# A change to a kernel

A Trainium2 kernel in Tile. Each change is traced through the code before it is run; then its result is given, and at the end why.

## The inputs

From the reference program:

~~~python
D_MODEL = 1024
BATCH = 1
SEQ = 512
DEPTH = 2
CHUNK = 64
EPS = 1e-6
A_HEADS = 4
A_WIDTH = D_MODEL
A_HEAD_DIM = A_WIDTH // A_HEADS
CONV_WIDTH = 4
B_HEADS = 8
B_WIDTH = D_MODEL
B_HEAD_DIM = B_WIDTH // B_HEADS
SB_BLOCK = 128
POOL_WINDOWS = (2, 4, 8, 16)
C_GROUPS = len(POOL_WINDOWS)
C_WIDTH = 2 * D_MODEL
C_GROUP_DIM = C_WIDTH // C_GROUPS
N_EVEN = (DEPTH + 1) // 2
N_ODD = DEPTH // 2
EVEN_SPLITS = [A_WIDTH] * 5 + [A_HEADS] * 2 + [B_WIDTH] * 4
EVEN_IN = sum(EVEN_SPLITS)
EVEN_OUT = A_WIDTH + B_WIDTH
ODD_IN = 2 * C_WIDTH
DEPTH_2 = 1
HQ_A = 8
HKV_A = 2
DH_A = 64
WINDOW = 128
BLOCK_A = 128
H_B = 4
DK_B = 128
DV_B = 256
GK_RANK = 16
GATE_NORMALIZER = 16.0
CHUNK_B = 64
SUB_B = 16
D_FF = 2816
CONV_W = 3
QA_W = HQ_A * DH_A
KVA_W = HKV_A * DH_A
QKB_W = H_B * DK_B
VB_W = H_B * DV_B
SPLITS = (QA_W, KVA_W, KVA_W, QKB_W, QKB_W, VB_W, VB_W, GK_RANK, D_MODEL, D_MODEL)
IN_W = QA_W + 2 * KVA_W + 2 * QKB_W + 2 * VB_W + GK_RANK + 2 * D_MODEL
def setup_inputs(seed=0):
    out = dict(first_inputs(seed))
    for name, value in second_inputs(seed + 1).items():
        if name != "x":
            out[name + "_2"] = value
    return out
def setup_inputs(seed=0):
    import zlib
    import numpy as np
    out = dict(_drawn_inputs(seed))
    spreads = {}
    factors = {'bias_i': 200.0,
     'head_norm_g': 3.841,
     'q_norm_g_2': 8.0,
     'k_norm_g_2': 8.0,
     'sinks_2': 200.0,
     'b_gk_2': 6.998,
     'gla_norm_g_2': 6.047,
     'conv_b_2': 8.0,
     'ln_ffn_g_2': 3.463}
    for name, (base, spread) in spreads.items():
        noise = np.random.default_rng([zlib.crc32(name.encode()), seed]).standard_normal(out[name].shape)
        drawn = base * np.exp(spread * noise) if base else spread * noise
        out[name] = jnp.asarray(drawn.astype(out[name].dtype))
    for name, factor in factors.items():
        out[name] = (out[name] * factor).astype(out[name].dtype)
    return out
~~~

## The kernel

This version passes the check below. Parts that the changes do not touch are left out, as marked.

~~~python
from collections import deque
from contextlib import ExitStack
import concourse.bass as bass
import concourse.tile as tile
from concourse import mybir
from concourse.masks import make_identity
from concourse._compat import with_exitstack
F32 = mybir.dt.float32
F32R = mybir.dt.float32r
BF16 = mybir.dt.bfloat16
U8 = mybir.dt.uint8
AF = mybir.ActivationFunctionType
ALU = mybir.AluOpType
AX = mybir.AxisListType
P = 128
T = 512
NT = 4
DM = 1024
KD = 8
EPS = 1e-6
NEG = -1.0e30
SLOTW = 528
PAD = 16
WINDOWS = (2, 4, 8, 16)
LEVELS = (64, 32, 16, 8, 4, 2, 1)
DFF = 2816
NFH = 11
MANUAL = False
NSLOTS = 44
NRAW = 3
NW = 4
@with_exitstack
def kernel_body(
    ctx: ExitStack,
    tc: tile.TileContext,
    x_d, pre_norm_g, post_norm_g, w_in_ab, conv_qk, bias_i, bias_f, head_norm_g, w_out_ab, w_in_c,
    pool_w, pool_scale, w_out_c, ln_mix_g, w_in_2, q_norm_g, k_norm_g, sinks, w_gk_up,
    b_gk, gla_norm_g, w_branch_a, w_branch_b, w_out_2, ln_ffn_g, w_ffn_in, conv_w,
    conv_b, w_ffn_out,
    out_d,
    stages=6,
):
    nc = tc.nc
    if MANUAL:
        ctx.enter_context(tc.manual_schedule())
    cp = ctx.enter_context(tc.tile_pool(name="cp", bufs=1))
    sb = ctx.enter_context(tc.tile_pool(name="sb", bufs=1))
    pp = ctx.enter_context(tc.tile_pool(name="pp", bufs=1, space=bass.MemoryType.PSUM))
    uid = [0]
    def nm(s):
        uid[0] += 1
        return f"{s}_{uid[0]}"
    def slot(s="s"):
        return sb.tile([P, SLOTW], F32, tag="slot", bufs=NSLOTS, name=nm(s))
    def accb():
        return pp.tile([P, T], F32, tag="acc", bufs=4, name=nm("acc"))
    def attb():
        return pp.tile([P, T], F32, tag="att", bufs=4, name=nm("att"))
    def small(w=8):
        return sb.tile([P, 40], F32, tag="small", bufs=12, name=nm("sm"))[:, :w]
    def R(ap):
        return ap.bitcast(F32R)
    def F(ap):
        return ap.bitcast(F32)
    def v4(ap, n=4):
        return ap.rearrange("p (a b) -> p a b", a=n)
    aset = [None, None]
    SETS = {AF.Exp: "le", AF.Ln: "le", AF.Sigmoid: "sig", AF.Silu: "silu", AF.Sqrt: "sqrt"}
    def act(out, in_, func, **kw):
        r = nc.scalar.activation(out, in_, func, **kw)
        if func in SETS:
            aset[0] = SETS[func]
        aset[1] = r
        return r
    def lnexp(after=None):
        if aset[0] == "le":
            return
        aset[0] = "le"
        with tc.issue_after((after or aset[1]).ins):
            nc.scalar.preload_act_table_set("natural_log_exp_and_others")
    tt = nc.vector.tensor_tensor
    stt = nc.vector.scalar_tensor_tensor
    ts_ = nc.vector.tensor_scalar
    mm = nc.tensor.matmul
    eps_c = cp.tile([P, 1], F32, tag="eps", name="eps_c")
    nc.vector.memset(eps_c, EPS)
    nc.scalar.preload_act_table_set("sqrt_and_others")
    ident = cp.tile([P, P], F32, tag="ident", name="ident")
    make_identity(nc, ident)
    def bcast_g(row_ap, eng=None):
        g = sb.tile([P, DM], F32, tag="gb", bufs=2, name=nm("gb"))
        (eng or nc.gpsimd).dma_start(g, row_ap.partition_broadcast(P))
        return g
    xs = [cp.tile([P, DM], F32, tag=f"x{i}", name=f"x{i}") for i in range(NT)]
    def load_x(i, eng):
        eng.dma_start(xs[i], x_d[0, i * P : (i + 1) * P, :])
    load_x(0, nc.sync)
    g_pre0 = bcast_g(pre_norm_g[0], nc.scalar)
    load_x(1, nc.sync)
    load_x(2, nc.scalar)
    load_x(3, nc.sync)
    junk = cp.tile([P, T], BF16, tag="junk", name="junk")
    col_of = {}
    cols = cp.tile([P, 3 * P], F32, tag="cols", name="cols")
    C = {}
    def col(name, j=0):
        c = col_of[name] + j
        return cols[:, c : c + 1]
    def load_consts():
        C["wg_raw"] = wg_raw = slot("wg_raw")
        nc.gpsimd.memset(wg_raw[:, 0 : 8 * 64], 0.0)
        wgv = wg_raw[:, 0 : 8 * 64].rearrange("p (k c) -> p k c", k=8)
        with nc.allow_non_contiguous_dma(reason="gate columns"):
            nc.sync.dma_start(wgv[:, :, 0:4], w_in_ab[0, :, 5120:5124].rearrange("(k p) c -> p k c", p=P))
            nc.sync.dma_start(wgv[:, :, 32:36], w_in_ab[0, :, 5124:5128].rearrange("(k p) c -> p k c", p=P))
        C["gbias"] = gbias = cp.tile([64, 1], F32, tag="gbias", name="gbias")
# ... lines 117 to 129 left out
        groups, cur, used = [], [], 0
        for name, ap, n in row_specs:
            if used + n > P:
                groups.append((cur, used))
                cur, used = [], 0
            cur.append((name, ap, n, used))
            used += n
        groups.append((cur, used))
        for gi, (lst, used) in enumerate(groups):
            rt = slot("rows")
            for name, ap, n, off in lst:
                col_of[name] = gi * P + off
                if name == "qn":
                    for r_, src in ((0, q_norm_g), (1, k_norm_g)):
                        for d_ in range(2):
                            nc.sync.dma_start(rt[off + r_ : off + r_ + 1, d_ * 64 : (d_ + 1) * 64], src)
                else:
                    nc.sync.dma_start(rt[off : off + n, 0:P], ap)
            pt = attb()
            nc.tensor.transpose(pt[:, :used], rt[:used, 0:P], ident[:used, :used])
            nc.vector.tensor_copy(cols[:, gi * P : gi * P + used], pt[:, :used])
        c = col_of["qn"]
        nc.vector.tensor_scalar(cols[:, c : c + 1], cols[:, c : c + 1], 0.125, None, ALU.mult)
        C["ones_c"] = ones_c = cp.tile([P, 1], F32, tag="ones", name="ones_c")
        nc.gpsimd.memset(ones_c, 1.0)
        C["negtri"] = negtri = cp.tile([P, P], F32, tag="negtri", name="negtri")
        nc.gpsimd.memset(negtri, -1.0)
        nc.gpsimd.affine_select(negtri, negtri, pattern=[[-1, P]], compare_op=ALU.is_gt, fill=0.0, base=0, channel_multiplier=1)
        C["negones"] = negones = cp.tile([P, P], F32, tag="negones", name="negones")
        nc.gpsimd.memset(negones, -1.0)
        C["triu"] = triu = cp.tile([P, P], F32, tag="triu", name="triu")
        nc.gpsimd.memset(triu, 1.0 / 16.0)
        nc.gpsimd.affine_select(triu, triu, pattern=[[1, P]], compare_op=ALU.is_ge, fill=0.0, base=0, channel_multiplier=-1)
        C["sel4"] = sel4 = slot("sel4")[:4, :T]
        nc.gpsimd.memset(sel4, 1.0)
        nc.gpsimd.affine_select(
            sel4.rearrange("p (a b) -> p a b", a=4), sel4.rearrange("p (a b) -> p a b", a=4),
            pattern=[[-1, 4], [0, P]], compare_op=ALU.is_equal, fill=0.0, base=0, channel_multiplier=1,
        )
    items = []
    bg = deque()
    pend = []
    def add(src, kt, cw, fn, pump=1):
        items.append((src, kt, cw, fn, pump))
    def pump(n=1):
        while n > 0 and bg:
            try:
                next(bg[0])
                n -= 1
            except StopIteration:
                bg.popleft()
    state = {"dma": 0, "split": 0, "n": 0, "free": NW}
    raws, splits = {}, {}
    anchor = []
    def do_dma():
        n = state["dma"]
        if n < len(items):
            src, kt, cw, fn, _ = items[n]
            if src is None:
                raws[n] = None
                state["dma"] += 1
                return
            raw = sb.tile([P, 1024], F32, tag="raw", bufs=NRAW, name=nm("raw"))
            rv = raw[:, : kt * cw].rearrange("p (k c) -> p k c", k=kt)
            nc.sync.dma_start(rv, src)
            raws[n] = raw
        state["dma"] += 1
    def do_split():
        n = state["split"]
        if n < len(items):
            if n >= state["dma"]:
                do_dma()
            src, kt, cw, fn, _ = items[n]
            raw = raws.pop(n)
            if raw is None:
                splits[n] = (None, None)
                state["split"] += 1
                return
            w = kt * cw
            wh = sb.tile([P, 1024], F32R, tag="wh", bufs=NW, name=nm("wh"))
            wl = sb.tile([P, 1024], F32R, tag="wl", bufs=NW, name=nm("wl"))
# ... lines 211 to 238 left out
    def split_ahead(lim):
        while state["split"] < min(len(items), lim) and state["free"] > 0:
            do_split()
    def mm3(ps, ah, al, bh, bl, start, stop):
        mm(ps, ah, bh, start=start, stop=False)
        mm(ps, ah, bl, start=False, stop=False)
        mm(ps, al, bh, start=False, stop=stop)
    def fm_src(W, r0, kt, c0, cw=P):
        return W[r0 : r0 + kt * P, c0 : c0 + cw].rearrange("(k p) c -> p k c", p=P)
    def mm_fm(ps, wh, wl, c0, xk, t0=0, t1=T):
        n = len(xk)
        for k in range(n):
            xh, xl = xk[k]
            mm3(ps[:, t0:t1], wh[:, k, c0 : c0 + P], wl[:, k, c0 : c0 + P], xh[:, t0:t1], xl[:, t0:t1], k == 0, k == n - 1)
    def add_fm(W, c0, xk, evac, pump_n=1):
        def fn(wh, wl):
            ps = accb()
            mm_fm(ps, wh, wl, 0, xk())
            evac(ps)
        add(fm_src(W, 0, KD, c0), KD, P, fn, pump_n)
    def add_fm_first(W, specs, xk):
        held = []
# ... lines 261 to 278 left out
        for j, (c0, evac) in enumerate(specs):
            add(fm_src(W, 0, KD, c0), KD, P, make(j, evac), 0)
    def run_pend():
        while pend:
            pend.pop(0)()
    def add_tm256(W, c0, xk, evac, pump_n=1, use_pend=False):
        held = []
        def f0(wh, wl):
            held.append((wh, wl))
            return 0
        def f1(wh, wl):
            held.append((wh, wl))
            x = xk()
            for b in range(2):
                ps = v4(accb(), 2)
                for j in range(2):
                    i = 2 * b + j
                    if use_pend and i == 3:
                        run_pend()
                    for k in range(KD):
                        h_, l_ = held[k // 4]
                        xh, xl = x[k]
                        sl = slice(i * P, (i + 1) * P)
                        mm3(ps[:, j, :], xh[:, sl], xl[:, sl], h_[:, k % 4, :], l_[:, k % 4, :], k == 0, k == KD - 1)
                evac(b, ps)
            return 2
        add(fm_src(W, 0, 4, c0, 256), 4, 256, f0, 0 if use_pend else pump_n)
        add(fm_src(W, 512, 4, c0, 256), 4, 256, f1, pump_n)
    def add_proj_tm(W, r0, kt, xk, half_cb, tail_cb=None, pump_n=1):
        chunks = [(k, min(2, kt - k)) for k in range(0, kt, 2)]
        nlast = 2
        for half in range(2):
            st = {}
            held = []
            def make(ci, half=half, st=st, held=held):
                k0, kn = chunks[ci]
                def go(i, wh, wl, k0, kn):
                    x = xk()
                    for k in range(kn):
                        xh, xl = x[k0 + k]
                        sl = slice(i * P, (i + 1) * P)
                        mm3(st["ps"][i], xh[:, sl], xl[:, sl], wh[:, k, :], wl[:, k, :], k0 + k == 0, k0 + k == kt - 1)
                def fn(wh, wl):
                    if ci == 0:
                        st["ps"] = [None] * NT
                    if ci < len(chunks) - nlast:
                        for i in range(NT):
                            if ci == 0:
                                st["ps"][i] = accb()
                            go(i, wh, wl, k0, kn)
                        return
                    held.append((wh, wl, k0, kn))
                    if ci == len(chunks) - 1:
                        for i in range(NT):
                            for h_ in held:
                                go(i, *h_)
                            half_cb(i, half, st["ps"][i])
                            if half == 1 and tail_cb is not None:
                                run_pend()
                                pend.append(tail_cb(i))
                        return len(held)
                    return 0
                return fn
            for ci, (k0, kn) in enumerate(chunks):
                add(
                    W[r0 + k0 * P : r0 + (k0 + kn) * P, half * 512 : half * 512 + 512].rearrange("(k p) c -> p k c", p=P),
                    kn, 512, make(ci), pump_n,
                )
    hT = {}
    def new_hT():
        h_ = sb.tile([P, KD, T], F32R, tag="hTh", bufs=1, name=nm("hTh"))
        l_ = sb.tile([P, KD, T], F32R, tag="hTl", bufs=1, name=nm("hTl"))
        hT["h"], hT["l"] = h_, l_
        hT["k"] = [(h_[:, k, :], l_[:, k, :]) for k in range(KD)]
    def hk():
        return hT["k"]
    def rstd(dst, ss, n):
        act(dst, ss, AF.Sqrt, bias=eps_c, scale=1.0 / n)
        nc.vector.reciprocal(dst, dst)
    def rstd_le(dst, ss, n, w):
        v, t_ = small(w), small(w)
        ts_(v, ss, 1.0 / n, EPS, ALU.mult, ALU.add)
        lnexp()
        act(t_, v, AF.Ln)
        act(dst, t_, AF.Exp, scale=-0.5)
        tt(t_, dst, dst, ALU.mult)
        tt(t_, t_, v, ALU.mult)
        ts_(t_, t_, -0.5, 1.5, ALU.mult, ALU.add)
        tt(dst, dst, t_, ALU.mult)
    def norm_tile(i, g):
        ss = small(1)
        xn = sb.tile([P, DM], F32, tag="xn", bufs=2, name=nm("xn"))
        act(xn, xs[i], AF.Square, accum_out=ss)
        rs = small(1)
        rstd(rs, ss, DM)
        stt(xn, xs[i], rs, g, ALU.mult, ALU.mult)
        def turn():
            if i == 0:
                new_hT()
            for b in range(2):
                pt = attb()
                for k in range(4):
                    nc.tensor.transpose(pt[:, k * P : (k + 1) * P], xn[:, (4 * b + k) * P : (4 * b + k + 1) * P], ident)
                hd = hT["h"][:, 4 * b : 4 * b + 4, i * P : (i + 1) * P]
                ld = hT["l"][:, 4 * b : 4 * b + 4, i * P : (i + 1) * P]
                last = act(hd, v4(pt), AF.Copy)
                tt(ld, v4(pt), F(hd), ALU.subtract)
            return last
        return turn
    def silu_all(lst):
        sg_ = []
        for a in lst:
            s = slot("sgm")
            last = act(s[:, :T], a[:, :T], AF.Sigmoid)
            sg_.append(s)
        lnexp(last)
        for a, s in zip(lst, sg_):
            tt(a[:, :T], a[:, :T], s[:, :T], ALU.mult)
    def split_fm(src, scale=None, hi=None):
        h_, l_ = slot("yh"), slot("yl")
        hv, lv = R(h_[:, :T]), R(l_[:, :T])
        if scale is None:
            act(hv, src, AF.Copy)
            tt(lv, src, F(hv), ALU.subtract)
        else:
            act(hv, src, AF.Copy, scale=scale)
            stt(lv, src, scale, F(hv), ALU.mult, ALU.subtract)
        return hv, lv
    def post_norm_cbs(g_post, g_next):
        ssq = {}
        yg = {}
        def half_cb(i, half, ps):
            if half == 0:
                ssq[i] = small(2)
                yg[i] = []
            act(junk[:, :T], ps, AF.Square, accum_out=ssq[i][:, half : half + 1])
            y = slot("yg")
            tt(y[:, :T], ps, g_post()[:, half * T : (half + 1) * T], ALU.mult)
            yg[i].append(y)
        def tail_cb(i):
            ss = small(1)
            tt(ss, ssq[i][:, 0:1], ssq[i][:, 1:2], ALU.add)
            rs = small(1)
            rstd(rs, ss, DM)
            for half in range(2):
                sl = slice(half * T, (half + 1) * T)
                stt(xs[i][:, sl], yg[i][half][:, :T], rs, xs[i][:, sl], ALU.mult, ALU.add)
            return norm_tile(i, g_next())
        return half_cb, tail_cb
    def resid_cbs(g_next):
        def half_cb(i, half, ps):
            sl = slice(half * T, (half + 1) * T)
            tt(xs[i][:, sl], ps, xs[i][:, sl], ALU.add)
        def tail_cb(i):
            return norm_tile(i, g_next())
        return half_cb, tail_cb
    gt = {}
    def layer_even():
        W = w_in_ab[0]
# ... lines 438 to 443 left out
        def gates(wh, wl):
            wgh = sb.tile([P, 1024], F32R, tag="wh", bufs=NW, name="wgh")
            wgl = sb.tile([P, 1024], F32R, tag="wl", bufs=NW, name="wgl")
            act(wgh[:, :512], C["wg_raw"][:, :512], AF.Copy)
            tt(wgl[:, :512], C["wg_raw"][:, :512], F(wgh[:, :512]), ALU.subtract)
            gps = accb()
            for k in range(KD):
                xh, xl = hk()[k]
                mm3(gps[:64, :], wgh[:, k * 64 : (k + 1) * 64], wgl[:, k * 64 : (k + 1) * 64], xh, xl, k == 0, k == KD - 1)
            G, a_, b_ = slot("G"), slot("ga"), slot("gb_")
            Gv, av, bv = G[:64, :T], a_[:64, :T], b_[:64, :T]
            act(Gv, gps[:64, :], AF.Identity, bias=C["gbias"])
            lnexp(act(av, Gv, AF.Abs))
            act(av, av, AF.Exp, scale=-1.0)
            act(av, av, AF.Ln, bias=1.0)
            stt(av, Gv, 0.0, av, ALU.min, ALU.subtract)
            onesr = slot("onesr")
            nc.gpsimd.memset(onesr[:64, :T], 1.0)
            nc.vector.tensor_tensor_scan(bv, onesr[:64, :T], av, 0.0, ALU.mult, ALU.add)
            B4, C4 = slot("B4"), slot("C4")
            C["M4"] = M4 = slot("M4")[:4, :T]
# ... lines 465 to 478 left out
        def conv(ps, m):
            a = slot("cv")
            act(a[:, :T], ps, AF.Copy, scale=col("conv_qk", 3 * 16 + m))
            for k in range(3):
                s = 3 - k
                stt(a[:, s:T], ps[:, : T - s], col("conv_qk", k * 16 + m), a[:, s:T], ALU.mult, ALU.add)
            return a
        def mlstm_items(h):
            q, k, v, o, z = [], [], [], [], []
            def conv_to(lst, m):
                return lambda ps: lst.append(conv(ps, m))
            def to_tm(lst, func):
                def ev(b, ps):
                    s = slot("tm")
                    act(v4(s[:, :T], 2), ps, func)
                    lst.append(s)
                return ev
            def conv_last(ps):
                k.append(conv(ps, 8 + 2 * h + 1))
                silu_all(q + k)
# ... lines 499 to 525 left out
            def rest():
                hx = [slot("hx"), slot("hx")]
                ss = small(4)
                for i in range(NT):
                    ps = attb()
                    for s in range(i + 1):
                        mm(ps[:, :256], sc[s][:, (i - s) * P : (i - s + 1) * P], v[s // 2][:, (s % 2) * 256 : (s % 2) * 256 + 256],
                           start=s == 0, stop=s == i)
                    for s in range(i + 1):
                        mm(ps[:, 256:257], sc[s][:, (i - s) * P : (i - s + 1) * P], C["ones_c"], start=s == 0, stop=s == i)
                    dn = small(1)
                    act(dn, ps[:, 256:257], AF.Abs)
                    tt(dn, dn, C["gcol"][:, i, 32 + h : 33 + h], ALU.max)
                    nc.vector.reciprocal(dn, dn)
                    dst = hx[i // 2][:, (i % 2) * 256 : (i % 2) * 256 + 256]
                    stt(dst, ps[:, :256], dn, o[i // 2][:, (i % 2) * 256 : (i % 2) * 256 + 256], ALU.mult, ALU.mult)
                    act(junk[:, :256], dst, AF.Square, accum_out=ss[:, i : i + 1])
                    yield
                rs = small(4)
                rstd_le(rs, ss, 256, 4)
                for i in range(NT):
                    dst = hx[i // 2][:, (i % 2) * 256 : (i % 2) * 256 + 256]
                    stt(dst, dst, rs[:, i : i + 1], z[i // 2][:, (i % 2) * 256 : (i % 2) * 256 + 256], ALU.mult, ALU.mult)
                yield
                for j in range(2):
                    pt = attb()
                    for i in range(NT):
                        nc.tensor.transpose(
                            pt[:, i * P : (i + 1) * P], hx[i // 2][:, (i % 2) * 256 + j * P : (i % 2) * 256 + (j + 1) * P], ident
                        )
                    y[2 * h + j] = split_fm(pt, col("hn", 2 * h + j))
                    yield
            def ev_v(b, ps):
                to_tm(v, AF.Copy)(b, ps)
                if b == 0:
                    bg.append(scores())
            def ev_z(b, ps):
                to_tm(z, AF.Copy)(b, ps)
                if b == 1:
                    for s in o:
                        act(s[:, :T], s[:, :T], AF.Sigmoid)
                    silu_all(z)
                    bg.append(rest())
            add_tm256(W, 2048 + h * 256, hk, ev_v)
            add_tm256(W, 3072 + h * 256, hk, to_tm(o, AF.Copy))
            add_tm256(W, 4096 + h * 256, hk, ev_z)
        QB, KB, VB, ZB = 5128, 6152, 7176, 8200
        def stick_items(pr):
            q, k, v, z = [], [], [], []
            def cp_to(lst, func, scale=1.0):
                def ev(ps):
                    s = slot("st")
                    act(s[:, :T], ps, func, scale=scale)
                    lst.append(s)
                return ev
            def head(hh):
                A = {}
                Rs = slot("Rs")
                for s in range(NT - 1, -1, -1):
                    n = T - s * P
                    zp = attb()
                    mm(zp[:, :n], k[hh][:, s * P : (s + 1) * P], q[hh][:, s * P : T], start=True, stop=True)
                    l_ = slot("l")
                    lnexp(act(l_[:, :n], zp[:, :n], AF.Abs))
                    act(l_[:, :n], l_[:, :n], AF.Exp, scale=-1.0)
                    act(l_[:, :n], l_[:, :n], AF.Ln, bias=1.0)
                    sp = slot("sp")
                    stt(sp[:, :n], zp[:, :n], 0.0, l_[:, :n], ALU.max, ALU.add)
                    stt(l_[:, :n], zp[:, :n], 0.0, l_[:, :n], ALU.min, ALU.subtract)
                    nc.gpsimd.affine_select(
                        sp[:, :P], sp[:, :P], pattern=[[1, P]], compare_op=ALU.is_gt, fill=0.0, base=0, channel_multiplier=-1
                    )
                    yield
                    ap = attb()
                    if s < NT - 1:
                        mm(ap[:, :n], C["negtri"], sp[:, :n], start=True, stop=False)
                        mm(ap[:, P:n], C["negones"], Rs[:, (s + 1) * P : T], start=False, stop=True)
                    else:
                        mm(ap[:, :n], C["negtri"], sp[:, :n], start=True, stop=True)
                    if s > 0:
                        nc.gpsimd.tensor_copy(Rs[:, s * P : (s + 1) * P], sp[:, :P])
                        if s < NT - 1:
                            tt(Rs[:, (s + 1) * P : T], Rs[:, (s + 1) * P : T], sp[:, P:n], ALU.add)
                    tt(l_[:, :n], ap[:, :n], l_[:, :n], ALU.add)
                    act(l_[:, :n], l_[:, :n], AF.Exp)
                    nc.gpsimd.affine_select(
                        l_[:, :P], l_[:, :P], pattern=[[1, P]], compare_op=ALU.is_gt, fill=0.0, base=0, channel_multiplier=-1
                    )
                    A[s] = l_
                    yield
                o = attb()
                for s in range(NT):
                    mm(o[:, s * P : T], v[s // 2][:, (s % 2) * 256 + hh * P : (s % 2) * 256 + (hh + 1) * P], A[s][:, : T - s * P],
                       start=s == 0, stop=s == NT - 1)
                yt = slot("yt")
                tt(yt[:, :T], o, z[hh][:, :T], ALU.mult)
                y[8 + 2 * pr + hh] = split_fm(yt[:, :T])
                yield
            c0 = pr * 256
            for j in range(2):
                add_fm(W, QB + c0 + j * P, hk, cp_to(q, AF.Copy, 128.0 ** -0.5), 3)
            for j in range(2):
                add_fm(W, KB + c0 + j * P, hk, cp_to(k, AF.Copy), 3)
            def ev_v(b, ps):
                s = slot("tm")
                act(v4(s[:, :T], 2), ps, AF.Copy)
                v.append(s)
            add_tm256(W, VB + c0, hk, ev_v, 3)
            for j in range(2):
                def ev_z(ps, j=j):
                    cp_to(z, AF.Copy)(ps)
                    if j == 1:
                        silu_all(z)
                        bg.append(head(0))
                        bg.append(head(1))
                add_fm(W, ZB + c0 + j * P, hk, ev_z, 3)
        for h in range(4):
            mlstm_items(h)
        for pr in range(4):
            stick_items(pr)
        gp, gn = {}, {}
        def load_g(wh=None, wl=None):
            pass
        half_cb, tail_cb = post_norm_cbs(lambda: gt["post0"], lambda: gt["pre1"])
        first = len(items)
        add_proj_tm(w_out_ab[0], 0, 16, lambda: y, half_cb, tail_cb, 3)
        gp["first"] = first
        hook(first, lambda: (gt.__setitem__("post0", bcast_g(post_norm_g[0])), gt.__setitem__("pre1", bcast_g(pre_norm_g[1]))))
    hooks = {}
    def hook(n, f):
        src, kt, cw, fn, pm = items[n]
        def fn2(wh, wl):
            f()
            return fn(wh, wl)
        items[n] = (src, kt, cw, fn2, pm)
    def layer_odd():
        W = w_in_c[0]
        rc = {}
        mixed = [None] * 16
        def consts():
            it = cp.tile([P, PAD], F32, tag="rc_it", name="rc_it")
            nc.gpsimd.iota(it, pattern=[[1, PAD]], base=1, channel_multiplier=0, allow_small_or_imprecise_dtypes=True)
            for g, w in enumerate(WINDOWS):
                r = cp.tile([P, PAD], F32, tag=f"rc{g}", name=f"rc{g}")
                nc.vector.tensor_scalar(r, it, float(w), None, ALU.min)
                nc.vector.reciprocal(r, r)
                rc[g] = r
        pooled = {}
        zs = {}
        def ev_p(m):
            g = m // 4
            w = WINDOWS[g]
            def ev(ps):
                if not rc:
                    consts()
                p_ = slot("p")
                nc.gpsimd.memset(p_[:, :PAD], 0.0)
                act(p_[:, PAD : PAD + T], ps, AF.Copy)
                cur, d, lo = p_, 1, 1
                while d < w:
                    nx = slot("ps")
                    tt(nx[:, lo : PAD + T], cur[:, lo : PAD + T], cur[:, lo - d : PAD + T - d], ALU.add)
                    cur, d = nx, 2 * d
                    lo = lo + d
                o = slot("po")
                stt(o[:, :T], cur[:, PAD : PAD + T], 1.0 / w, p_[:, PAD : PAD + T], ALU.mult, ALU.subtract)
                t_ = small(PAD)
                tt(t_, cur[:, PAD : 2 * PAD], rc[g], ALU.mult)
                tt(o[:, :PAD], t_, p_[:, PAD : 2 * PAD], ALU.subtract)
                pooled[m] = split_fm(o[:, :T])
            return ev
        def ev_z(m):
            def ev(ps):
                s = slot("z")
                act(s[:, :T], ps, AF.Silu)
                zs[m] = s
            return ev
        def p_items(g):
            for m in range(4 * g, 4 * g + 4):
                add_fm(W, m * P, hk, ev_p(m), 0)
        def z_items(g):
            for m in range(4 * g, 4 * g + 4):
                add_fm(W, 2048 + m * P, hk, ev_z(m), 0)
        def mix_items(g):
            def make(e2):
                def fn(wh, wl):
                    xk = [pooled[4 * g + k] for k in range(4)]
                    for j in range(2):
                        m = 4 * g + 2 * e2 + j
                        ps = accb()
                        mm_fm(ps, wh, wl, j * P, xk)
                        yt = slot("yt")
                        stt(yt[:, :T], ps, col("pscale", m), zs[m][:, :T], ALU.mult, ALU.mult)
                        mixed[m] = split_fm(yt[:, :T])
                return fn
            for e2 in range(2):
                add(fm_src(pool_w[0, g], 0, 4, e2 * 256, 256), 4, 256, make(e2), 0)
        add_fm_first(W, [(m * P, ev_p(m)) for m in range(3)], hk)
        add_fm(W, 3 * P, hk, ev_p(3), 0)
        p_items(1)
        z_items(0)
        mix_items(0)
        p_items(2)
        z_items(1)
        mix_items(1)
        p_items(3)
        z_items(2)
        mix_items(2)
        z_items(3)
        mix_items(3)
        half_cb, tail_cb = post_norm_cbs(lambda: gt["post1"], lambda: gt["mix"])
        first = len(items)
        add_proj_tm(w_out_c[0], 0, 16, lambda: mixed, half_cb, tail_cb, 0)
        hook(first, lambda: (gt.__setitem__("post1", bcast_g(post_norm_g[1])), gt.__setitem__("mix", bcast_g(ln_mix_g[0]))))
    b2 = {}
    def block2_consts():
        mb = cp.tile([P, T], BF16, tag="swam", name="swam")
        mf = slot("mf")
        nc.gpsimd.memset(mf[:, :256], 0.0)
        nc.gpsimd.affine_select(mf[:, :256], mf[:, :256], pattern=[[-1, 256]], compare_op=ALU.is_ge, fill=NEG, base=P, channel_multiplier=1)
        nc.gpsimd.affine_select(mf[:, :256], mf[:, :256], pattern=[[1, 256]], compare_op=ALU.is_gt, fill=NEG, base=0, channel_multiplier=-1)
        nc.gpsimd.tensor_copy(mb[:, 0:256], mf[:, :256])
        nc.gpsimd.tensor_copy(mb[:, 256:512], mf[:, :256])
        b2["mask"] = mb
        ib = cp.tile([P, P], BF16, tag="identb", name="identb")
        nc.gpsimd.tensor_copy(ib, ident)
        b2["identb"] = ib
        sk = cp.tile([P, 8], F32, tag="sinks", name="sinks_b")
        nc.gpsimd.dma_start(sk, sinks[0].partition_broadcast(P))
        b2["sinks"] = sk
        lm = cp.tile([P, len(LEVELS), 64], U8, tag="lmask", name="lmask")
        for li, L in enumerate(LEVELS):
            f = slot("lmf")
            nc.gpsimd.memset(f[:, :64], 1.0)
            fv = f[:, :64].rearrange("p (n l) -> p n l", l=L)
            nb = 64 // L
            nc.gpsimd.affine_select(fv, fv, pattern=[[-2 * L, nb], [0, L]], compare_op=ALU.is_ge, fill=0.0, base=0, channel_multiplier=1)
            nc.gpsimd.affine_select(fv, fv, pattern=[[2 * L, nb], [0, L]], compare_op=ALU.is_ge, fill=0.0, base=L - 1, channel_multiplier=-1)
            nc.gpsimd.tensor_copy(lm[:, li, :], f[:, :64])
        b2["lm"] = lm
    def layer_two():
        W = w_in_2[0]
        QA, KA, QB, KB, VB, RB, LR, GA, GB = 0, 512, 768, 1280, 1792, 2816, 3840, 3856, 4880
# ... lines 769 to 773 left out
        def ev_qa(c):
            def ev(b, ps):
                for j in range(2):
                    i = 2 * b + j
                    if c == 0:
                        q[i] = slot("q")
                    act(q[i][:, c * 256 : (c + 1) * 256], ps[:, j, :], AF.Copy)
            return ev
        def ev_kv(b, ps):
            kv[b] = slot("kv")
            act(v4(kv[b][:, :T], 2), ps, AF.Copy)
            if b == 1:
                bg.append(swa())
# ... lines 787 to 866 left out
            def post(i, nmx, sums, ops):
                es = small(8)
                tt(es, sk8, nmx, ALU.add)
                act(es, es, AF.Exp)
                tt(es, es, sums, ALU.add)
                nc.vector.reciprocal(es, es)
                y_ = slot("ya")
                tt(v4(y_[:, :T], 8), v4(ops, 8), es.unsqueeze(2).to_broadcast([P, 8, 64]), ALU.mult)
                yt.append(y_)
# ... lines 876 to 908 left out
            def gates():
                for i in range(NT):
                    g_ = attb()
                    mm(g_, lr[:17, i * P : (i + 1) * P], up[:17, :T], start=True, stop=True)
                    a = slot("ls")
                    lnexp(act(a[:, :T], g_, AF.Abs))
                    act(a[:, :T], a[:, :T], AF.Exp, scale=-1.0)
                    act(a[:, :T], a[:, :T], AF.Ln, bias=1.0)
                    stt(a[:, :T], g_, 0.0, a[:, :T], ALU.min, ALU.subtract)
                    ls[i] = a
                    yield
            bg.append(gates())
        def gla_items(h):
            qk, v, r = [], [], []
            def ev_to(scale):
                def ev(ps):
                    s = slot("qk")
                    act(s[:, :T], ps, AF.Copy, scale=scale)
                    qk.append(s)
                return ev
            def ev_v(b, ps):
                s = slot("v")
                act(v4(s[:, :T], 2), ps, AF.Copy)
                v.append(s)
            def ev_r(b, ps):
                s = slot("r")
                act(v4(s[:, :T], 2), ps, AF.Copy)
                r.append(s)
                if b == 1:
                    silu_all(r)
                    bg.append(gla())
            def gla():
# ... lines 941 to 950 left out
                A = slot("A")
                tt(v4(A[:, :T]), v4(dp), ident.unsqueeze(1).to_broadcast([P, NT, P]), ALU.mult)
                yield
                for li, L in enumerate(LEVELS):
                    nb = T // (2 * L)
                    bv = b_[:, :T].rearrange("p (n two l) -> p n two l", two=2, l=L)
                    E = slot("E")
# ... lines 958 to 1039 left out
        add_tm256(W, QA, hk, ev_qa(0), 1, use_pend=True)
        add_tm256(W, QA + 256, hk, ev_qa(1), 1)
        add_tm256(W, KA, hk, ev_kv, 1)
        add(fm_src(W, 0, KD, LR, 16), KD, 16, lr_fn, 1)
        for h in range(4):
            gla_items(h)
        sg = {}
        def ev_g(key):
            def ev(ps):
                s = slot("sg")
                act(s[:, :T], ps, AF.Copy)
                sg[key] = s
            return ev
        for m in range(8):
            add_fm(W, GA + m * P, hk, ev_g(("a", m)), 3)
        for m in range(8):
            add_fm(W, GB + m * P, hk, ev_g(("b", m)), 3)
        mg = []
        def br_a(m2):
            def fn(wh, wl):
                pump(1000)
                if m2 == 0:
                    sg["after"] = aset[1]
                for j in range(2):
                    m = 2 * m2 + j
                    ps = accb()
                    mm_fm(ps, wh, wl, j * P, ya)
                    s = sg[("a", m)]
                    with tc.issue_after(sg["after"].ins):
                        act(s[:, :T], s[:, :T], AF.Sigmoid)
                    tt(s[:, :T], ps, s[:, :T], ALU.mult)
            return fn
        def br_b(m):
            def fn(wh, wl):
                ps = accb()
                mm_fm(ps, wh, wl, 0, yb)
                s = sg[("b", m)]
                with tc.issue_after(sg["after"].ins):
                    act(s[:, :T], s[:, :T], AF.Sigmoid)
                tt(s[:, :T], ps, s[:, :T], ALU.mult)
                tt(s[:, :T], s[:, :T], sg[("a", m)][:, :T], ALU.add)
                mg.append(split_fm(s[:, :T]))
            return fn
        for m2 in range(4):
            add(fm_src(w_branch_a[0], 0, 4, m2 * 256, 256), 4, 256, br_a(m2), 0)
            for j in range(2):
                add(fm_src(w_branch_b[0], 0, KD, (2 * m2 + j) * P), KD, P, br_b(2 * m2 + j), 0)
        half_cb, tail_cb = resid_cbs(lambda: gt["ffn"])
        first = len(items)
        add_proj_tm(w_out_2[0], 0, KD, lambda: mg, half_cb, tail_cb, 0)
        hook(first, lambda: gt.__setitem__("ffn", bcast_g(ln_ffn_g[0])))
        gs = {}
        av = {}
        def ev_a(m):
            def ev(ps):
                a = slot("a")
                act(a[:, :T], ps, AF.Identity, scale=col("cw", 2 * 22 + m), bias=col("cb", m))
                for k in range(2):
                    s = 2 - k
                    stt(a[:, s:T], ps[:, : T - s], col("cw", k * 22 + m), a[:, s:T], ALU.mult, ALU.add)
                act(a[:, :T], a[:, :T], AF.Silu)
                av[m] = a
            return ev
        def ev_u(m):
            def ev(ps):
                a = av.pop(m)
                tt(a[:, :T], ps, a[:, :T], ALU.mult)
                gs[m] = split_fm(a[:, :T])
            return ev
        for f in range(2):
# ... lines 1110 to 1113 left out
            if f == 0:
                add_fm_first(w_ffn_in[0], seq[:3], hk)
                seq = seq[3:]
            for c0, ev in seq:
                add_fm(w_ffn_in[0], c0, hk, ev, 0)
            if f == 0:
                half_cb, _ = resid_cbs(None)
                add_proj_tm(w_ffn_out[0], 0, NFH, lambda: [gs[m] for m in range(NFH)], half_cb, None, 0)
            else:
                half_cb0, _ = resid_cbs(None)
                def half_cb(i, half, ps):
                    half_cb0(i, half, ps)
                    sl = slice(half * T, (half + 1) * T)
                    nc.sync.dma_start(out_d[0, i * P : (i + 1) * P, sl], xs[i][:, sl])
                add_proj_tm(w_ffn_out[0], NFH * P, NFH, lambda: [gs[NFH + m] for m in range(NFH)], half_cb, None, 0)
    layer_even()
    if stages >= 2:
# ... lines 1131 to 1134 left out
    if stages < 3:
        for i in range(NT):
            nc.sync.dma_start(out_d[0, i * P : (i + 1) * P, :], xs[i])
_INS = ['x', 'pre_norm_g', 'post_norm_g', 'w_in_ab', 'conv_qk', 'bias_i', 'bias_f', 'head_norm_g', 'w_out_ab', 'w_in_c',
        'pool_w', 'pool_scale', 'w_out_c', 'ln_mix_g_2', 'w_in_2', 'q_norm_g_2', 'k_norm_g_2', 'sinks_2', 'w_gk_up_2',
        'b_gk_2', 'gla_norm_g_2', 'w_branch_a_2', 'w_branch_b_2', 'w_out_2', 'ln_ffn_g_2', 'w_ffn_in_2', 'conv_w_2',
        'conv_b_2', 'w_ffn_out_2']
_OUTS = [((1, 512, 1024), 'float32')]
def kernel(**inputs):
# ... lines 1144 to 1150 left out
    for name in _INS:
        a = _np.ascontiguousarray(inputs[name])
        arrays[f"in_{name}_dram"] = a
        args.append(nc.dram_tensor(f"in_{name}_dram", a.shape, _mybir.dt.from_np(a.dtype), kind="ExternalInput").ap())
    for i, (shape, dtype) in enumerate(_OUTS):
        dt = _mybir.dt.from_np(_np.dtype(dtype))
        args.append(nc.dram_tensor(f"out_{i}_dram", shape, dt, kind="ExternalOutput").ap())
# ... lines 1158 to 1163 left out
~~~

## The check

Each version is built for the chip and then run in the instruction-level simulator with its race detector on. The run must end, and the outputs must be finite and agree with the reference within bounds. A version can fail by a data race, a semaphore race, a deadlock, NaN or inf, wrong values, a read of memory that it has not written, or a refusal by the build. The simulator fills memory that was never written with NaN and refuses most reads of bytes that still belong to an earlier tile. Tile gives a tile its slot at its first write; tiles of one tag take their slots in the order in which the code first writes them, while other ready work may be reordered; a deadlock over slots is found when the kernel is built.

## Change 1, to the kernel above

~~~diff
--- before.py
+++ after.py
@@ -26,9 +26,9 @@
 DFF = 2816
 NFH = 11
 MANUAL = False
-NSLOTS = 44
+NSLOTS = 47
 NRAW = 3
-NW = 4
+NW = 3
 @with_exitstack
 def kernel_body(
     ctx: ExitStack,
@@ -157,6 +157,10 @@
         nc.gpsimd.affine_select(negtri, negtri, pattern=[[-1, P]], compare_op=ALU.is_gt, fill=0.0, base=0, channel_multiplier=1)
         C["negones"] = negones = cp.tile([P, P], F32, tag="negones", name="negones")
         nc.gpsimd.memset(negones, -1.0)
+        for n_ in ("negtri",):
+            r_ = cp.tile([P, P], F32R, tag=n_ + "_r", name=n_ + "_r")
+            nc.vector.tensor_copy(r_, C[n_])
+            C[n_ + "_r"] = r_
         C["triu"] = triu = cp.tile([P, P], F32, tag="triu", name="triu")
         nc.gpsimd.memset(triu, 1.0 / 16.0)
         nc.gpsimd.affine_select(triu, triu, pattern=[[1, P]], compare_op=ALU.is_ge, fill=0.0, base=0, channel_multiplier=-1)
@@ -394,9 +398,9 @@
         lnexp(last)
         for a, s in zip(lst, sg_):
             tt(a[:, :T], a[:, :T], s[:, :T], ALU.mult)
-    def split_fm(src, scale=None, hi=None):
+    def split_fm(src, scale=None, n=T):
         h_, l_ = slot("yh"), slot("yl")
-        hv, lv = R(h_[:, :T]), R(l_[:, :T])
+        hv, lv = R(h_[:, :n]), R(l_[:, :n])
         if scale is None:
             act(hv, src, AF.Copy)
             tt(lv, src, F(hv), ALU.subtract)
@@ -572,11 +576,13 @@
         QB, KB, VB, ZB = 5128, 6152, 7176, 8200
         def stick_items(pr):
             q, k, v, z = [], [], [], []
-            def cp_to(lst, func, scale=1.0):
+            last = {}
+            def ev_qk(lst, j, scale=None):
                 def ev(ps):
-                    s = slot("st")
-                    act(s[:, :T], ps, func, scale=scale)
-                    lst.append(s)
+                    lst.append(split_fm(ps, scale))
+                    if "qk" not in last:
+                        last["qk"] = slot("qk3")
+                    act(last["qk"][:, j * P : (j + 1) * P], ps[:, 3 * P : T], AF.Copy, scale=1.0 if scale is None else scale)
                 return ev
             def head(hh):
                 A = {}
@@ -584,7 +590,11 @@
                 for s in range(NT - 1, -1, -1):
                     n = T - s * P
                     zp = attb()
-                    mm(zp[:, :n], k[hh][:, s * P : (s + 1) * P], q[hh][:, s * P : T], start=True, stop=True)
+                    if s < NT - 1:
+                        kl, ql = slice(s * P, (s + 1) * P), slice(s * P, T)
+                        mm3(zp[:, :n], k[hh][0][:, kl], k[hh][1][:, kl], q[hh][0][:, ql], q[hh][1][:, ql], True, True)
+                    else:
+                        mm(zp[:, :n], last["qk"][:, (2 + hh) * P : (3 + hh) * P], last["qk"][:, hh * P : (hh + 1) * P], start=True, stop=True)
                     l_ = slot("l")
                     lnexp(act(l_[:, :n], zp[:, :n], AF.Abs))
                     act(l_[:, :n], l_[:, :n], AF.Exp, scale=-1.0)
@@ -595,10 +605,13 @@
                     nc.gpsimd.affine_select(
                         sp[:, :P], sp[:, :P], pattern=[[1, P]], compare_op=ALU.is_gt, fill=0.0, base=0, channel_multiplier=-1
                     )
+                    if s < NT - 1:
+                        sph, spl = split_fm(sp[:, :n], None, n)
                     yield
                     ap = attb()
                     if s < NT - 1:
-                        mm(ap[:, :n], C["negtri"], sp[:, :n], start=True, stop=False)
+                        mm(ap[:, :n], C["negtri_r"], sph, start=True, stop=False)
+                        mm(ap[:, :n], C["negtri_r"], spl, start=False, stop=False)
                         mm(ap[:, P:n], C["negones"], Rs[:, (s + 1) * P : T], start=False, stop=True)
                     else:
                         mm(ap[:, :n], C["negtri"], sp[:, :n], start=True, stop=True)
@@ -611,29 +624,33 @@
                     nc.gpsimd.affine_select(
                         l_[:, :P], l_[:, :P], pattern=[[1, P]], compare_op=ALU.is_gt, fill=0.0, base=0, channel_multiplier=-1
                     )
-                    A[s] = l_
+                    A[s] = split_fm(l_[:, :n], None, n) if s < NT - 1 else l_
                     yield
                 o = attb()
-                for s in range(NT):
-                    mm(o[:, s * P : T], v[s // 2][:, (s % 2) * 256 + hh * P : (s % 2) * 256 + (hh + 1) * P], A[s][:, : T - s * P],
-                       start=s == 0, stop=s == NT - 1)
+                for s in range(NT - 1):
+                    vs = slice((s % 2) * 256 + hh * P, (s % 2) * 256 + (hh + 1) * P)
+                    mm3(o[:, s * P : T], v[s // 2][0][:, vs], v[s // 2][1][:, vs], A[s][0], A[s][1], s == 0, False)
+                mm(o[:, 3 * P : T], last["v"][:, hh * P : (hh + 1) * P], A[NT - 1][:, :P], start=False, stop=True)
                 yt = slot("yt")
                 tt(yt[:, :T], o, z[hh][:, :T], ALU.mult)
                 y[8 + 2 * pr + hh] = split_fm(yt[:, :T])
                 yield
             c0 = pr * 256
             for j in range(2):
-                add_fm(W, QB + c0 + j * P, hk, cp_to(q, AF.Copy, 128.0 ** -0.5), 3)
+                add_fm(W, QB + c0 + j * P, hk, ev_qk(q, j, 128.0 ** -0.5), 3)
             for j in range(2):
-                add_fm(W, KB + c0 + j * P, hk, cp_to(k, AF.Copy), 3)
+                add_fm(W, KB + c0 + j * P, hk, ev_qk(k, 2 + j), 3)
             def ev_v(b, ps):
-                s = slot("tm")
-                act(v4(s[:, :T], 2), ps, AF.Copy)
-                v.append(s)
+                v.append(split_fm(ps.rearrange("p a b -> p (a b)")))
+                if b == 1:
+                    last["v"] = slot("v3")
+                    act(last["v"][:, :256], ps[:, 1, :], AF.Copy)
             add_tm256(W, VB + c0, hk, ev_v, 3)
             for j in range(2):
                 def ev_z(ps, j=j):
-                    cp_to(z, AF.Copy)(ps)
+                    s = slot("st")
+                    act(s[:, :T], ps, AF.Copy)
+                    z.append(s)
                     if j == 1:
                         silu_all(z)
                         bg.append(head(0))
~~~

### Trace

**1. The hunks, in order.**
- `NSLOTS` 44→47 and `NW` 4→3: tag `slot` gains three buffers; tags `wh` and `wl` lose one each.
- `negtri_r`: a new F32R `[128,128]` tile in `cp`, copied from `negtri` on VectorE.
- `split_fm` gains a width `n`; each call still takes two `slot` tiles.
- `ev_qk` replaces `cp_to`: each q or k block becomes a pair, and one `qk3` tile per `pr` keeps columns 384:512.
- The `zp` matmul: `mm3` on pairs for s<3, a plain matmul on `qk3` for s=3.
- `sp` is split into `sph`, `spl`, which feed two matmuls into `ap`.
- `A[s]` becomes a pair for s<3; `o` uses `mm3` and one final matmul on `v3`.
- `ev_v` makes two pairs plus `v3`; `ev_z` is inlined.

**2. SBUF.** A slot is 528×4 = 2112 B. The change is +3×2112 − 2×4096 + 512 = −1344 B per partition, so space shrinks.

**3. `NW = 3`.** `add_tm256` and `add_proj_tm` (`nlast = 2`) hold two weight pairs. `add_fm_first` is given three specs, equal to the three buffers. `gates` takes a `wh` and a `wl` of its own. The deciding lines in `do_split`, `run_items` and `add_fm_first` are left out, so this stays open.

**4. Writers before readers.**
- `qk3` is written at j=0,1 (q, scaled) and j=2,3 (k). The s=3 matmul reads blocks `2+hh` and `hh`, all written before `bg.append(head(0))`.
- `v3` comes from `ps[:, 1, :]` at b=1, so i = 2·1+1 = 3; the read `hh*P:(hh+1)*P` lies within its 256 columns.
- `sph`, `spl` and the `A[s]` pairs are written and read at width n = 256, 384, 512 for s = 2, 1, 0.
- `negtri_r` is copied after the `affine_select` on `negtri`.

Each new read has its writer.

**5. Operands and PSUM flags.** Every `mm3` operand is written through the `R(...)` view in `split_fm`, and `negtri_r` is written as F32R. The s=3 matmuls pair F32 with F32. `split_fm(ps)` gives VectorE one PSUM input and one SBUF input; the Trainium skill, "PSUM — Partial Sum Buffer", allows one PSUM tensor input. In `ap`, `start=True` covers `:n`, and the later matmuls add inside it. In `o`, s=0 starts over 0:512, and s=1, s=2 and the last matmul add on 128:512, 256:512 and 384:512. The sums equal the old ones.

**6. What holds `slot` tiles for long?** `y[2 * h + j] = split_fm(...)` keeps 8 pairs, 16 tiles. Each `pr` adds `y[8 + 2 * pr + hh]`, 4 tiles. All are read in both halves of `add_proj_tm(w_out_ab[0], 0, 16, lambda: y, ...)`. Half 0 holds all four `acc` buffers until k=15, so half 1 cannot start and no `y` tile is freed before `y[15]` exists. At the start of the heads of `pr`, `y` holds 16 + 4·pr tiles: 16, 20, 24, 28.

The inputs of one `pr` now hold q 4, k 4, `qk3` 1, v 4, `v3` 1, z 2 = 16 tiles, against 8 before.

**7. The old code as a check of the count.** At pr=3: 28 + 8 = 36, plus `Rs`, four `l_` and one `sp` = 42 at most, within 44. The method agrees with the old constant.

**8. New code, pr=3, head 0.** The projection items that follow take a `slot` only in `half_cb`, after all 16 k, so nothing else interleaves. The base is 28 + 16 = 44.
- `silu_all(z)`: two `sgm`, 46, then freed, 44.
- s=3: `l_` 45, `sp` 46; `tensor_copy(Rs[:, 384:512], sp[:, :P])` writes `Rs`, 47.
- `sp` has been read by `mm(ap, negtri, sp)` and the copy, so it is freed: 46. `l_` stays as `A[3]`.
- s=2: `l_` 47; `sp = slot("sp")` asks for the 48th.

**9. Can reordered work free one of the 47?**
- q[0] and k[0] are last read by the `mm3` into `zp` at s=0. `att` tiles are first written in code order: `zp`(2), `ap`(2), `zp`(1), and so on. The first write of `ap`(2) is `mm(ap[:, :n], C["negtri_r"], sph, ...)`, and `sph` is made from the waiting `sp`. So the later `zp` tiles wait behind it.
- q[1], k[1] and `qk3` have last readers in head 1, further down the same `att` order.
- v, `v3` and `A[3]` are read into `o`, a later `att` tile; z is read with `o`.
- `Rs` is read into `ap`(2) and later. `l_`(2) is read by `tt(l_, ap, l_, ALU.add)`.
- `y` is held by step 6.

Every holder waits on the write that needs the slot. The cycle is closed, and it needs no unprinted line about pumping.

**10. Is the limit met earlier?** A head has 9 yields, and each item pumps 3. Where `run_items` places the pump is left out. With the pump either before or after `fn`, and no backlog, steps 1–3 of head 0 come before the first q item of the next `pr`.

For pr=2 the base is 24 + 16 = 40. `Rs`, `A[3]`, `l_`(2), `sp`, `sph`, `spl` bring 46; the matmuls into `ap`(2) and the `Rs` update free three, 43. The next q item writes `yh`, `yl` and `qk3`: 46. `split_fm(l_[:, :n], None, n)` takes `yh`, 47, and `yl` asks for the 48th while `l_` is still its source. `zp`(1) may run, but `ap`(1) needs a later slot, so `zp`(0) and the release of q[0] and k[0] stay blocked. The same cycle is likely to close here already.

For pr=1 the base is 36: at s=1 the count is 36 + `Rs` + `A[3]` + 3 + 2 + 4 = 47, which just fits.

**11. Weighing.** Space, writers, operand types and accumulation flags close in steps 2, 4 and 5. `NW = 3` is unsettled, and a shortage there would also be a slot deadlock. The shortage in tag `slot` is certain at pr=3 on every schedule, at the `sp` tile of s=2, and probable at pr=2. A deadlock over slots is found when the kernel is built, before any value is computed. The forecast is a deadlock.

Verdict before the run: it deadlocks (chance of passing: 4 in 100).

### Result

The version deadlocked.

~~~text
DeadlockException: Deadlock detected!
Tile gb_1312_7563 (needed by I-7564, InstDMACopy from kernel.py::92) is waiting for a slot of tag 'gb' of pool 'sb' (bufs=2); all of that tag's slots are held by gb_804_4990, gb_805_4992.
Tile yh_635_4125 (needed by I-4127, InstActivation from kernel.py::70) is waiting for a slot of tag 'slot' of pool 'sb' (bufs=47); all of that tag's slots are held by Rs_613_4031, l_615_4034, l_633_4117, qk3_575_3867, sp_634_4121, st_556_3790, v3_546_3724, yh_162_1176, yh_172_1293, yh_254_1905, yh_260_1920, yh_342_2532, yh_352_2649, yh_409_2985, yh_412_2994, yh_475_3366, yh_489_3415, yh_509_3515, yh_537_3612, yh_541_3667, yh_544_3720, yh_573_3863, yh_591_3942, yh_605_3991, yh_609_4022, yh_625_4091, yh_630_4109, yl_163_1177, yl_173_1294, yl_255_1906, yl_261_1921, yl_343_2533, yl_353_2650, yl_41 [cut]
Tile acc_688_4414 (needed by I-4415, InstMatmult from kernel.py::247) is waiting for a slot of tag 'acc' of pool 'pp' (bufs=4); all of that tag's slots are held by acc_656_4194, acc_659_4247, acc_666_4308, acc_671_4341.
Tile wh_709_4523 (needed by I-4525, InstActivation from kernel.py::70) is waiting for a slot of tag 'wh' of pool 'sb' (bufs=3); all of that tag's slots are held by wh_668_4335, wh_675_4375, wh_692_4445.
Tile raw_739_4640 (needed by I-4641, InstDMACopy from kernel.py::198) is waiting for a slot of tag 'raw' of pool 'sb' (bufs=3); all of that tag's slots are held by raw_687_4412, raw_705_4491, raw_723_4571.
If the tiles on a line above must be live at the same time, raise bufs= for their tag or give some of them another tag.
  line 1175, in kernel: with _tile.TileContext(nc) as tc:
~~~

## Trying a fix

Tag `slot` is short, as step 11 says, but earlier: v3_546 with qk3_575 puts head 1 of pr=1 beside the projections of pr=2, likely at s=1, where yh_635 would split sp_634. Count: `y` 22, q[1], k[1], v, `v3`, z[1] 10, next q, k, `qk3` 9, `Rs`, `A[3]`, `A[2]`, `l_`, `sp` 6: 47; the printed list is cut. The `split_fm` pairs, including those of `sp` and `A[s]`, set it off. Even without the overlap pr=3 starts at 44. A repair can end the overlap and move the temporary pairs out of `slot`. Tags `gb` and `xn` lie idle during the heads, but the `gb` tiles loaded in `hook` must come after them. `A[3]` needs 512 B, within the 1344 B saved.

~~~diff
--- before.py
+++ after.py
@@ -399,6 +399,10 @@
         for a, s in zip(lst, sg_):
             tt(a[:, :T], a[:, :T], s[:, :T], ALU.mult)
-    def split_fm(src, scale=None, n=T):
-        h_, l_ = slot("yh"), slot("yl")
+    def split_fm(src, scale=None, n=T, tag=None):
+        if tag is None:
+            h_, l_ = slot("yh"), slot("yl")
+        else:
+            big = sb.tile([P, DM], F32, tag=tag, bufs=2, name=nm(tag))
+            h_, l_ = big[:, :T], big[:, T:]
         hv, lv = R(h_[:, :n]), R(l_[:, :n])
         if scale is None:
@@ -596,5 +600,5 @@
                     else:
                         mm(zp[:, :n], last["qk"][:, (2 + hh) * P : (3 + hh) * P], last["qk"][:, hh * P : (hh + 1) * P], start=True, stop=True)
-                    l_ = slot("l")
+                    l_ = slot("l") if s < NT - 1 else sb.tile([P, P], F32, tag="l3", bufs=1, name=nm("l3"))
                     lnexp(act(l_[:, :n], zp[:, :n], AF.Abs))
                     act(l_[:, :n], l_[:, :n], AF.Exp, scale=-1.0)
@@ -607,5 +611,5 @@
                     )
                     if s < NT - 1:
-                        sph, spl = split_fm(sp[:, :n], None, n)
+                        sph, spl = split_fm(sp[:, :n], None, n, "gb")
                     yield
                     ap = attb()
@@ -625,5 +629,5 @@
                         l_[:, :P], l_[:, :P], pattern=[[1, P]], compare_op=ALU.is_gt, fill=0.0, base=0, channel_multiplier=-1
                     )
-                    A[s] = split_fm(l_[:, :n], None, n) if s < NT - 1 else l_
+                    A[s] = split_fm(l_[:, :n], None, n, "gb" if s == 0 else "xn") if s < NT - 1 else l_
                     yield
                 o = attb()
@@ -656,4 +660,5 @@
                         bg.append(head(0))
                         bg.append(head(1))
+                        pump(1000)
                 add_fm(W, ZB + c0 + j * P, hk, ev_z, 3)
         for h in range(4):
~~~

At pr=3 the base of 44 plus `Rs`, `l_` and `sp` is 47, an exact fit; the `zp` matmuls at s=0 then free four. Tag `xn` holds `A[2]` and `A[1]`; `gb` holds one `sp` pair, then `A[0]`. With `pump(1000)` both heads precede the `gb` loads in `hook`. Space stays 832 B below the passing kernel. The risks are a slot missed in the exact fit, and `NW = 3` with `add_fm_first`, whose code is left out; a pass is likelier. Chance of passing: 73 in 100.

The patched version passed the check.

The pass confirms that the patch cures the shortage for the check; the patched version was not run on a chip. `pump(1000)`, the `gb` and `xn` pairs and the `l3` tile were not tried apart. Given up is the code-order interleaving of heads with the next projections. By the count this is needed at pr=2 (26+10+9+3 = 48) but likely not at pr=1 (44). A later `hook` is another place to mend the `gb` order.

## Why change 1 failed

The rule, from the check's slot order: when the live tiles of a tag fill its `bufs`, the next tile waits, and at least one holder must be releasable by work that does not need the waiting tile, reordered work included; otherwise the build finds a deadlock. Before the change, unsplit tiles protected these lines: the same point of head 1 held 22+5+4+5 = 36 of 44.

On a chip. The build stops while the instructions are being ordered, so no program exists and nothing reaches a chip.

The trace in hindsight. Steps 6, 8 and 9 decided it: the live count in `slot` and the cycle through `sp`, `ap` and the `att` order. The site was wrong. Step 10 says of pr=1 "47, which just fits"; that counts head 0 only, and head 1 likely meets the limit first, ahead of the pr=2 and pr=3 sites of step 11. Step 10 rested on the left-out `run_items`; the tile numbers agree with three pumps between items. Step 3 left `NW = 3` open; the patched version keeps it and passes, so it is no second fault. Step 5's "The sums equal the old ones" is too strong: `mm3` leaves out the product of the two low parts, and the pass shows only that the outputs stay within the check's bounds.

To carry over. When a change adds live tiles to a shared tag, as the hi/lo pairs do here, recount the live tiles of that tag against `bufs` at each first write of one, between the yields of the background generators too. Where the count goes over, ask whether a holder can be released without the waiting tile. Include the second head, where the next group's inputs have already been written and earlier results are still held.
